# A change to a kernel

A Trainium2 kernel in Tile for eight cores. Each change is traced through the code before it is run; then its result is given, and at the end why.

## The inputs

From the reference program:

~~~python
D_MODEL = 1024
BATCH = 1
SEQ = 1024
DEPTH = 1
ML_WIDTH = D_MODEL // 2
ML_HEADS = 4
ML_HEAD_DIM = ML_WIDTH // ML_HEADS
ML_CHUNK = 128
G_WIDTH = D_MODEL // 4
G_HEADS = 4
G_HEAD_DIM = G_WIDTH // G_HEADS
G_CHUNK = 128
C_WIDTH = D_MODEL // 4
C_GROUPS = 4
CONV_WIDTH = 31
MIX_WIDTH = ML_WIDTH + G_WIDTH + C_WIDTH
P_IN = 4 * ML_WIDTH + 2 * ML_HEADS + 2 * G_WIDTH + 2 * C_WIDTH
N_EXPERTS = 16
N_GROUPS = 4
EXPERTS_PER_GROUP = N_EXPERTS // N_GROUPS
TOP_K = 2
D_EXPERT = D_MODEL // 2
DEEPNORM_ALPHA = (2.0 * DEPTH) ** 0.25
DEEPNORM_BETA = (8.0 * DEPTH) ** -0.25
LN_EPS = 1e-5
kernel_name = "hybrid_mlstm_gmlp_conv_groupmoe_deepnorm"
~~~

The reference program's inputs, by name, type and shape, before any split over the cores:

~~~text
x: bfloat16 [1, 1024, 1024]
w_in: bfloat16 [1, 1024, 3080]
b_in: bfloat16 [1, 3080]
mlstm_norm_w: bfloat16 [1, 512]
gmlp_norm_w: bfloat16 [1, 256]
gmlp_norm_b: bfloat16 [1, 256]
gmlp_ws: bfloat16 [1, 4, 128, 128]
gmlp_bs: bfloat16 [1, 4, 128]
conv_w: bfloat16 [1, 31, 256]
conv_b: bfloat16 [1, 256]
conv_norm_w: bfloat16 [1, 256]
conv_norm_b: bfloat16 [1, 256]
w_out: bfloat16 [1, 1024, 1024]
ln1_w: bfloat16 [1, 1024]
ln1_b: bfloat16 [1, 1024]
router_w: bfloat16 [1024, 16]
router_b: bfloat16 [16]
w_gate: bfloat16 [1, 16, 1024, 512]
w_up: bfloat16 [1, 16, 1024, 512]
w_down: bfloat16 [1, 16, 512, 1024]
ln2_w: bfloat16 [1, 1024]
ln2_b: bfloat16 [1, 1024]
~~~

## The kernel

This version passes the check below. Parts that the changes do not touch are left out, as marked.

~~~python
from concourse import bass, mybir
BF = mybir.dt.bfloat16
F32 = mybir.dt.float32
U32 = mybir.dt.uint32
I32 = mybir.dt.int32
ALU = mybir.AluOpType
ACTF = mybir.ActivationFunctionType
AX = mybir.AxisListType
ALPHA = 2.0 ** 0.25
GROUPS = [list(range(8))]
BIG = 1.0e30
def input_shard_spec():
    half = (None, None, None, "hbm")
    return {"w_gate": half, "w_up": half, "w_down": (None, None, "hbm", None)}
def bc(ap, shape):
    return ap.to_broadcast(shape)
def kernel(tc, ins, outs):
    build(tc, ins, outs, None)
def build(tc, ins, outs, stage):
    nc = tc.nc
    gp = nc.gpsimd
    V_, A_, T_ = nc.vector, nc.scalar, nc.tensor
    out = outs[0]
    pid_v = nc.vector.partition_id()
    lv = nc.vector.snap(pid_v // 2)
    pid_sp = nc.sync.partition_id()
    SYNC = mybir.DependencyInfo(mybir.DependencyClass.Sync, mybir.DependencyReason.DATA)
    from contextlib import ExitStack
    ctx = ExitStack()
    with ctx:
        cst = ctx.enter_context(tc.sbuf_pool(name="cst", bufs=1))
        wk = ctx.enter_context(tc.sbuf_pool(name="wk", bufs=1))
        ps = ctx.enter_context(tc.psum_pool(name="ps", bufs=6))
        py_ = ctx.enter_context(tc.psum_pool(name="py", bufs=2))
        ctx.enter_context(tc.manual_schedule())
        def psum(shape, dt=F32, name="ps"):
            return ps.tile(shape, dt, name=name, tag="ps")
        def psum_y(shape, dt=F32):
            return py_.tile(shape, dt, name="py", tag="py")
        def gate(dmas, after):
            for d in dmas:
                tc.add_manual_dep(d.ins, after.ins.name, SYNC, reason="load order")
        gmark = cst.tile([1, 16], F32, name="gmark")
        def mark_after_last(j):
            return gp.memset(gmark[:, j:j + 1], 0.0)
        st = wk.tile([128, 8, 536], BF, name="st", tag="YA")
        gr = wk.tile([128, 8, 18], F32, name="gr")
        xall = tc.dram_tile([8, 128, 1024], BF, name="xall")
        xhalf = [xall[:, :, hf * 512:(hf + 1) * 512] for hf in range(2)]
        block = ExitStack()
        cc = block.enter_context(tc.collective(replica_groups=GROUPS, shared_outs=[st[:], gr[:]] + xhalf, sems=4))
        def gather_all(j, dst, src, **kw):
            inc = cc.remote_dma_broadcast_einops(dst, src, remote_sem=cc.sems[j], **kw)
            cc.wait_inc(cc.sems[j], inc, acquire=[dst])
        wz = cst.tile([128, 512], BF, name="wz")
        V_.memset(wz[:], 0.0)
        def warm(n, ap=None):
            ap = wz[:] if ap is None else ap
            p = psum([128, 512])
            for _ in range(n):
                T_.matmul(p[:, 0:ap.shape[-1]], lhsT=wz[:, 0:128], rhs=ap, start=True, stop=True)
        idf = cst.tile([128, 128], F32, name="idf")
        idb = cst.tile([128, 128], BF, name="idb")
        gp.memset(idf[:], 0.0)
        gp.affine_select(out=idf[:], in_=idf[:], compare_op=ALU.not_equal, fill=1.0, base=0,
                         pattern=[[-1, 128]], channel_multiplier=1)
        x = ins["x"][0]
        w_in = ins["w_in"][0].rearrange("(k p) c -> p k c", p=128)
        xo = wk.tile([128, 1024], BF, name="xo")
        xh = wk.tile([32, 1024], BF, name="xh", tag="XH")
        brow = cst.tile([128, 3080], BF, name="brow")
        cw_r = cst.tile([31, 256], BF, name="cw_r")
        wif = wk.tile([128, 8, 8], BF, name="wif")
        A_.dma_start(out=cw_r[:], in_=ins["conv_w"][0])
        A_.preload_act_table_set("natural_log_exp_and_others")
        V_.memset(brow[:, 0:1540].bitcast(F32), 0.0)
        gp.memset(brow[:, 1540:3080].bitcast(F32), 0.0)
        A_.dma_start(out=wif[:], in_=w_in[:, :, 2048:2056])
        A_.dma_start(out=brow[0:1, :], in_=ins["b_in"][:, :])
        nc.sync.dma_start(out=xo[:], in_=x[bass.ds(pid_sp * 128, 128), :])
        pv = nc.sync.snap((pid_sp * 128 + 992) % 1024)
        nc.sync.dma_start(out=xh[:], in_=x[bass.ds(pv, 32), :])
        wk_ = wk.tile([128, 8, 512], BF, name="wk_", tag="A1")
        wv_ = wk.tile([128, 8, 512], BF, name="wv_", tag="A2")
        wqc = wk.tile([128, 2, 8, 512], BF, name="wqc", tag="B")
        wq_, wc_ = wqc[:, 0], wqc[:, 1]
        wgm = wk.tile([128, 8, 512], BF, name="wgm", tag="YB")
        w_out = wk.tile([128, 8, 1024], BF, name="w_out", tag="D")
        w_ov = ins["w_out"][0].rearrange("(k p) c -> p k c", p=128)
        def wload(t, c0, n=512):
            return nc.sync.dma_start(out=t, in_=w_in[:, :, c0:c0 + n])
        wload(wk_[:], 512)
        wload(wv_[:], 1024)
        cb_row = cst.tile([128, 256], BF, name="cb_row")
        gp.memset(cb_row[:], 0.0)
        nc.sync.dma_start(out=cb_row[0:1, :], in_=ins["conv_b"][:, :])
        bs_r = cst.tile([128, 128], BF, name="bs_r")
        gp.memset(bs_r[:], 0.0)
        nc.sync.dma_start(out=bs_r[0:4, :], in_=ins["gmlp_bs"][0])
        bq4 = cst.tile([128, 128], BF, name="bq4")
        gp.memset(bq4[:], 0.0)
        nc.sync.dma_start(out=bq4[0:4, :], in_=ins["b_in"][0, 0:512].rearrange("(h d) -> h d", h=4))
        wload(wq_, 0)
        wload(wc_, 2568)
        rowv = wk.tile([128, 2048], BF, name="rowv", tag="WD")
        gp.memset(rowv[:].bitcast(F32), 0.0)
        for j, k in enumerate(("ln1_w", "ln1_b")):
            nc.sync.dma_start(out=rowv[0:1, j * 1024:(j + 1) * 1024], in_=ins[k][:, :])
        onesb = cst.tile([128, 160], BF, name="onesb")
        V_.memset(onesb[:], 0.0)
        V_.memset(onesb[0:1, :], 1.0)
        onesf = cst.tile([128, 128], F32, name="onesf")
        V_.memset(onesf[:], 1.0)
        one1 = cst.tile([1, 1], F32, name="one1")
        V_.memset(one1[:], 1.0)
        epst = cst.tile([128, 1], F32, name="epst")
        V_.memset(epst[:], 1e-5 / (ALPHA * ALPHA))
        nhalf = cst.tile([128, 4], F32, name="nhalf")
        V_.memset(nhalf[:], -0.5)
        vx = wk.tile([128, 4, 130], BF, name="vx")
        V_.memset(vx[:, :, 128:130], 1.0)
        cmk = cst.tile([128, 8, 8], F32, name="cmk")
        V_.memset(cmk[:], 1.0)
        rst = cst.tile([128, 32], F32, name="rst")
        V_.memset(rst[:], 1.0)
        V_.memset(rst[:].rearrange("p (h r) -> p h r", r=8)[:, :, 0:1], 0.0)
        itf = wk.tile([128, 2, 12], F32, name="itf")
        V_.memset(itf[:], 0.0)
        warm(9)
        V_.tensor_copy(idb[:], idf[:])
        triu = cst.tile([128, 128], F32, name="triu")
        gp.affine_select(out=triu[:], in_=onesf[:], compare_op=ALU.is_ge, fill=0.0, base=0,
                         pattern=[[1, 128]], channel_multiplier=-1)
        gp.affine_select(out=cmk[:], in_=cmk[:], compare_op=ALU.is_ge, fill=0.0, base=-1,
                         pattern=[[1, 8], [-1, 8]], channel_multiplier=0)
        bigm = cst.tile([128, 128], F32, name="bigm")
        V_.tensor_scalar(bigm[:], triu[:], -BIG, BIG, ALU.mult, ALU.add)
        ida = cst.tile([128, 2, 128], BF, name="ida")
        V_.tensor_scalar(ida[:, 0], idf[:], 1.1875, None, ALU.mult)
        V_.tensor_scalar(ida[:, 1], idf[:], ALPHA - 1.1875, None, ALU.mult)
        maskr = cst.tile([128, 1, 8], F32, name="maskr")
        V_.tensor_copy(maskr[:], cmk[:, bass.ds(pid_v, 1), :])
        pen = cst.tile([128, 1, 8], F32, name="pen")
        V_.tensor_scalar(pen[:], maskr[:], BIG, -BIG, ALU.mult, ALU.add)
        def iota(shape, pattern, mult, base=0, dt=F32, name="io"):
            t = cst.tile(shape, dt, name=name)
            gp.iota(t[:], pattern=pattern, base=base, channel_multiplier=mult, allow_small_or_imprecise_dtypes=True)
            return t
        io128 = iota([128, 128], [[1, 128]], 0, dt=BF, name="io128")
        io8 = iota([128, 8], [[1, 8]], 0, name="io8")
        io9 = iota([128, 9], [[128, 9]], 0, name="io9")
        kio = iota([128, 11], [[1, 11]], 0, name="kio")
        sval = iota([128, 8], [[128, 8]], 1, name="sval")
        thr = iota([128, 11, 3], [[128, 11], [-128, 3]], 0, name="thr")
        thx = cst.tile([128, 11, 3], F32, name="thx")
        W4 = cst.tile([128, 8, 4], F32, name="W4")
        gp.iota(W4[:, :, 0:1], pattern=[[0, 8], [0, 1]], base=0, channel_multiplier=1, allow_small_or_imprecise_dtypes=True)
        gp.iota(W4[:, :, 1:2], pattern=[[128, 8], [0, 1]], base=0, channel_multiplier=0, allow_small_or_imprecise_dtypes=True)
        onesq = cst.tile([128, 128], BF, name="onesq")
        ncum = cst.tile([128, 128], BF, name="ncum")
        f16 = cst.tile([128, 16], BF, name="f16")
        foldw = cst.tile([128, 8, 128], BF, name="foldw")
        pm = {nt: cst.tile([128, 128], F32, name="pm%d" % nt) for nt in (1, 2)}
        def pool_constants():
            gp.tensor_scalar(thx[:], thr[:], 1024.0, 0.5, ALU.is_ge, ALU.mult)
            gp.tensor_tensor(thr[:], thr[:], thx[:], ALU.add)
            gp.memset(onesq[:], 1.0)
            gp.memset(ncum[:], 0.0)
            gp.affine_select(out=ncum[:], in_=ncum[:], compare_op=ALU.is_ge, fill=-1.0, base=-1,
                             pattern=[[1, 128]], channel_multiplier=-1)
        def pool_constants2():
            gp.memset(foldw[:], 0.0)
            gp.tensor_copy(f16[:], idf[:, 0:16])
            for j in range(1, 8):
                gp.tensor_tensor(f16[:], f16[:], idf[:, j * 16:(j + 1) * 16], ALU.add)
            for m in range(8):
                gp.tensor_copy(foldw[:, m, m * 16:(m + 1) * 16], f16[:])
            for nt in (1, 2):
                nq = 8 // nt
                if nt > 1:
                    gp.memset(pm[nt][:], 0.0)
                for b in range(nt):
                    q = slice(b * nq * 16, (b + 1) * nq * 16)
                    gp.tensor_scalar(pm[nt][q, q].rearrange("p (n a) -> p n a", a=16),
                                     bc(f16[q].unsqueeze(1), [nq * 16, nq, 16]), 1.0 / nq, None, ALU.mult)
        def rstd_of(var_ap, eps, n, name):
            t = wk.tile([128, n], F32, name=name)
            V_.tensor_scalar(t[:], var_ap, eps, None, ALU.add)
            gp.tensor_tensor(t[:], t[:], nhalf[:, 0:n], ALU.pow)
            return t
        cwT = cst.tile([128, 2, 31], F32, name="cwT")
        pt = psum([128, 2, 32], BF)
        for g in range(2):
            T_.transpose(pt[:, g, 0:31], cw_r[:, g * 128:(g + 1) * 128], idb[0:31, 0:31])
        A_.mul(cwT[:], pt[:, :, 0:31], 0.5)
        diag = wk.tile([128, 2, 32, 128], BF, name="diag", tag="C")
        def diag_pool(g, j0):
            n = min(4, 31 - j0)
            gp.tensor_tensor(diag[:, g, j0:j0 + n], bc(idb[:].unsqueeze(1), [128, n, 128]),
                             bc(cwT[:, g, j0:j0 + n].unsqueeze(2), [128, n, 128]), ALU.mult)
        dj = iter(range(20))
        def diag_dve(n):
            for _ in range(n):
                j = next(dj, None)
                if j is not None:
                    V_.tensor_scalar(diag[:, 1, j], idb[:], cwT[:, 1, j:j + 1], None, ALU.mult)
# ... lines 207 to 210 left out
        xT = wk.tile([128, 8, 160], BF, name="xT")
        for hf in range(2):
            pt = psum([128, 4, 160], BF)
            for j in range(4):
                k = hf * 4 + j
                T_.transpose(pt[:, j, 32:160], xo[:, k * 128:(k + 1) * 128], idb[:])
                T_.transpose(pt[:, j, 0:32], xh[:, k * 128:(k + 1) * 128], idb[0:32, 0:32])
            (V_.tensor_copy if hf == 0 else A_.copy)(xT[:, hf * 4:hf * 4 + 4, :], pt[:])
        diag_dve(8)
        pys = [psum_y([128, 512]), psum_y([128, 512])]
# ... lines 221 to 226 left out
        def bias(p, b0, n):
            T_.matmul(p[:], lhsT=onesb[:, 0:128], rhs=brow[:, b0:b0 + n], start=True, stop=False)
        bias(p_if, 2048, 8)
        def proj(p, wt, c0, n, ks=range(8)):
            for k in ks:
                T_.matmul(p[:], lhsT=xT[:, k, 32:160], rhs=wt[:, k, c0:c0 + n], start=False, stop=(k == 7))
        proj(p_if, wif, 0, 8)
        def k_mm(ks):
            for k in ks:
                T_.matmul(p_k[:], lhsT=xT[:, k, 32:160], rhs=wk_[:, k, :], start=False, stop=(k == 7))
        bias(p_k, 512, 512)
        k_mm(range(0, 4))
        ifs = wk.tile([128, 8], F32, name="ifs")
        V_.tensor_copy(ifs[:], p_if[:])
        nab = wk.tile([128, 4], F32, name="nab")
        V_.scalar_tensor_tensor(nab[:], ifs[:, 4:8], -1.0, ifs[:, 4:8], ALU.mult, ALU.min)
        ex = wk.tile([128, 4], F32, name="ex")
        A_.activation(ex[:], nab[:], ACTF.Exp)
        ln = wk.tile([128, 4], F32, name="ln")
        A_.activation(ln[:], ex[:], ACTF.Ln, bias=1.0)
        diag_dve(3)
        lf = wk.tile([128, 4], F32, name="lf")
# ... lines 249 to 254 left out
        rcol = wk.tile([128, 4], F32, name="rcol")
# ... lines 256 to 260 left out
        bg = wk.tile([128, 8], F32, name="bg")
        V_.tensor_copy(bg[:], pb[:])
        snd = wk.tile([128, 536], BF, name="snd")
# ... lines 264 to 266 left out
        ksb = wk.tile([128, 512], BF, name="ksb")
# ... lines 268 to 272 left out
        cm = wk.tile([128, 4, 128], F32, name="cm", tag="CM")
        for h in range(4):
            V_.tensor_tensor_scan(cm[:, h, :], pR[:, h, :], onesf[:], -3.0e38, ALU.max, ALU.bypass)
        wls = wk.tile([128, 4], F32, name="wls")
        V_.tensor_sub(wls[:], rcol[:], cm[:, :, 127])
        wl = wk.tile([128, 4], F32, name="wl")
        A_.activation(wl[:], wls[:], ACTF.Exp)
        V_.tensor_add(sc8[:, 0:4], bg[:, 4:8], cm[:, :, 127])
        kw = wk.tile([128, 4, 128], BF, name="kw")
# ... lines 282 to 285 left out
        kT = wk.tile([128, 4, 128], BF, name="kT")
# ... lines 287 to 289 left out
        for hf in range(2):
            pc = psum([128, 2, 130])
            for j in range(2):
                h = hf * 2 + j
                T_.matmul(pc[:, j, :], lhsT=kw[:, h], rhs=vx[:, h, :], start=True, stop=True)
            (V_.tensor_copy if hf == 0 else A_.copy)(sndv[:, hf * 2:hf * 2 + 2, :], pc[:])
        mT = wk.tile([128, 4, 128], F32, name="mT", tag="MT")
        V_.tensor_tensor(mT[:], cm[:], bc(bigm[:].unsqueeze(1), [128, 4, 128]), ALU.add)
        ET = wk.tile([128, 4, 128], F32, name="ET", tag="ET")
        def et(h):
            A_.activation(ET[:, h, :], mT[:, h, :], ACTF.Exp, bias=rcol[:, h:h + 1], scale=-1.0)
        et(0)
        et(1)
        gather_all(0, st[:], snd[:], repeat="R p f -> S p R f")
        mark = mark_after_last(0)
        rw = cst.tile([128, 8, 16], BF, name="rw")
        wo_ = wk.tile([128, 8, 512], BF, name="wo_", tag="A1")
        late = [nc.sync.dma_start(out=rw[:], in_=ins["router_w"].rearrange("(k p) e -> p k e", p=128))]
        def vload(key, n):
            t = cst.tile([128, n], BF, name="v_" + key)
            src = ins[key][:].unsqueeze(0) if key == "router_b" else ins[key][:, :]
            late.append(nc.sync.dma_start(out=t[:], in_=bc(src, [128, n])))
            return t[:]
        cnw, cnb = vload("conv_norm_w", 256), vload("conv_norm_b", 256)
        ws_r = cst.tile([128, 4, 128], BF, name="ws_r")
        late.append(nc.sync.dma_start(out=ws_r[:], in_=ins["gmlp_ws"][0].rearrange("h t s -> t h s")))
        gp.affine_select(out=ws_r[:], in_=ws_r[:], compare_op=ALU.is_ge, fill=0.0, base=0,
                         pattern=[[0, 4], [-1, 128]], channel_multiplier=1)
        late.append(wload(wgm[:], 2056))
        gnw, gnb = vload("gmlp_norm_w", 256), vload("gmlp_norm_b", 256)
        mnw, rb_t = vload("mlstm_norm_w", 512), vload("router_b", 16)
        late.append(wload(wo_[:], 1536))
        late.append(nc.sync.dma_start(out=w_out[:, 4:8], in_=w_ov[:, 4:8]))
        late.append(nc.sync.dma_start(out=w_out[:, 0:4], in_=w_ov[:, 0:4]))
        l1w, l1b = vload("ln1_w", 1024), vload("ln1_b", 1024)
        gate(late, mark)
        V_.tensor_copy(kT[:], ptk[:])
        diag_dve(31)
        rmax = wk.tile([128, 4], F32, name="rmax")
        rscr = wk.tile([128, 128], F32, name="rscr", tag="RT0")
# ... lines 330 to 337 left out
        qT = wk.tile([128, 4, 128], BF, name="qT")
# ... lines 339 to 342 left out
        hc = wk.tile([128, 1024], BF, name="hc", tag="HC")
        cT = wk.tile([128, 2, 160], BF, name="cT")
# ... lines 345 to 349 left out
        def conv_proj(g):
            for j in (1, 0):
                c0 = j * 256 + g * 128
                for k in range(8):
                    T_.matmul(pab[g][j][:], lhsT=wc_[:, k, c0:c0 + 128], rhs=xT[:, k, :], start=False, stop=(k == 7))
            th = wk.tile([128, 160], F32, name="th%d" % g)
            A_.activation(th[:], pab[g][1][:], ACTF.Tanh, scale=0.5)
            return th
        def conv_glu(g, th):
            V_.scalar_tensor_tensor(cT[:, g, :], th[:], 1.0, pab[g][0][:], ALU.add, ALU.mult)
            V_.tensor_scalar(cT[:, g, 0:32], cT[:, g, 0:32], maskr[:, 0, 0:1], None, ALU.mult)
# ... lines 361 to 365 left out
        PT = wk.tile([128, 4, 128], BF, name="PT")
        V_.tensor_tensor(PT[:], pS[:], ET[:], ALU.mult)
        th1 = conv_proj(1)
        nloc = wk.tile([128, 4, 130], F32, name="nloc")
# ... lines 370 to 387 left out
        l1c = cst.tile([128, 16], BF, name="l1c")
# ... lines 389 to 392 left out
        wsT = cst.tile([128, 4, 128], BF, name="wsT")
        ag = st[:, :, 520:536].bitcast(F32)
        am = wk.tile([128, 4, 8], F32, name="am")
        gm = wk.tile([128, 4, 8], F32, name="gm")
        mrb = bc(maskr[:], [128, 4, 8])
        V_.tensor_tensor(gm[:], ag[:, :, 4:8].rearrange("p r h -> p h r"), mrb, ALU.mult)
        gsc = wk.tile([128, 32], F32, name="gsc")
# ... lines 400 to 406 left out
        M = wk.tile([128, 4], F32, name="M")
# ... lines 408 to 410 left out
        wt = wk.tile([128, 4, 8], F32, name="wt")
        A_.activation(wt[:], am[:], ACTF.Exp)
        mm = wk.tile([128, 4], F32, name="mm")
        V_.tensor_tensor(mm[:], rmax[:], M[:], ALU.max)
        f12 = wk.tile([128, 3, 4], F32, name="f12")
# ... lines 416 to 418 left out
        sst = wk.tile([128, 8, 4, 130], BF, name="sst", tag="A2")
# ... lines 420 to 430 left out
        rwx = cst.tile([128, 8, 16], F32, name="rwx")
        gp.tensor_tensor(rwx[:], rw[:], bc(l1c[:, 0:8].unsqueeze(2), [128, 8, 16]), ALU.mult)
        proj(p_g, wgm, 0, 512)
        bst2 = wk.tile([128, 6], F32, name="bst2")
        V_.bn_stats(bst2[:], pcv[:])
        mv2 = wk.tile([128, 2], F32, name="mv2")
        V_.bn_aggr(mv2[:], bst2[:])
        rsc = rstd_of(mv2[:, 1:2], 1e-5, 1, "rsc")
        c1 = wk.tile([128, 256], F32, name="c1", tag="MT")
        V_.scalar_tensor_tensor(c1[:], pcv[:], mv2[:, 0:1], cnw, ALU.subtract, ALU.mult)
        V_.scalar_tensor_tensor(c1[:], c1[:], rsc[:], cnb, ALU.mult, ALU.add)
        ug = wk.tile([128, 512], F32, name="ug", tag="XH")
        c2 = wk.tile([128, 256], F32, name="c2", tag="RR")
# ... lines 444 to 447 left out
        num = wk.tile([128, 4, 130], F32, name="num")
        zb = wk.tile([128, 256], BF, name="zb")
        bst = wk.tile([128, 6], F32, name="bst")
        mv = wk.tile([128, 2], F32, name="mv")
        z1 = wk.tile([128, 256], F32, name="z1", tag="RT0")
        pns = []
        for hf in range(2):
            pn = psum([128, 2, 130])
            for j in range(2):
                h = hf * 2 + j
                for r in range(8):
                    T_.matmul(pn[:, j, :], lhsT=qT[:, h, :], rhs=sst[:, r, h, :], start=(r == 0), stop=(r == 7))
            pns.append(pn)
        def numer(hf):
            for j in range(2):
                h = hf * 2 + j
                V_.scalar_tensor_tensor(num[:, h, :], pns[hf][:, j, :], f12[:, 1, h:h + 1], nloc[:, h, :],
                                        ALU.mult, ALU.add)
# ... lines 466 to 481 left out
        hT = wk.tile([128, 8, 128], BF, name="hT", tag="HT")
        hTl = wk.tile([128, 2, 128], BF, name="hTl")
# ... lines 484 to 493 left out
        hbf = wk.tile([128, 256], F32, name="hbf", tag="ET")
        V_.tensor_tensor(hbf[:], pz[:].rearrange("p h d -> p (h d)"), ug[:, 0:256], ALU.mult)
        og = wk.tile([128, 512], F32, name="og")
        A_.copy(hc[:, 512:768], hbf[:])
        hlo = wk.tile([128, 256], BF, name="hlo")
        gp.tensor_tensor(hlo[:], hbf[:], hc[:, 512:768], ALU.subtract)
        A_.activation(og[:], p_o[:], ACTF.Tanh, scale=0.5)
        den = wk.tile([128, 4], F32, name="den")
        V_.scalar_tensor_tensor(den[:], num[:, :, 128], -1.0, num[:, :, 128], ALU.mult, ALU.max)
        bs4 = wk.tile([128, 4, 6], F32, name="bs4")
        mv4 = wk.tile([128, 4, 2], F32, name="mv4")
        rden = wk.tile([128, 4], F32, name="rden")
# ... lines 506 to 513 left out
        vs = wk.tile([128, 4], F32, name="vs")
# ... lines 515 to 517 left out
        ogm = wk.tile([128, 512], F32, name="ogm", tag="MT")
        V_.scalar_tensor_tensor(ogm[:], og[:], 1.0, mnw, ALU.add, ALU.mult)
        ha = wk.tile([128, 4, 128], F32, name="ha", tag="CM")
# ... lines 521 to 526 left out
        def outproj(parts, stop=False, ns=(0, 1)):
            for n in ns:
                c = slice(n * 512, (n + 1) * 512)
                for i, (l, k) in enumerate(parts):
                    T_.matmul(pys[n][:], lhsT=l, rhs=w_out[:, k, c], start=False, stop=(stop and i == len(parts) - 1))
# ... lines 532 to 540 left out
        cs = cst.tile([128, 2, 16], F32, name="cs")
# ... lines 542 to 556 left out
        st1 = wk.tile([128, 2, 6], F32, name="st1")
        rsb = wk.tile([128, 1024], F32, name="rsb", tag="A1")
# ... lines 559 to 561 left out
        mv1 = wk.tile([128, 2], F32, name="mv1")
        V_.bn_aggr(mv1[:], st1[:].rearrange("p a b -> p (a b)"))
        rs1 = rstd_of(mv1[:, 1:2], 1e-5, 1, "rs1")
        x1 = wk.tile([128, 1024], F32, name="x1", tag="RT0")
        x1b = wk.tile([128, 1024], BF, name="x1b", tag="XB")
        def ln1(n, step):
            c = slice(n * 512, (n + 1) * 512)
            if step == 0:
                V_.scalar_tensor_tensor(x1[:, c], rsb[:, c], mv1[:, 0:1], l1w[:, c], ALU.subtract, ALU.mult)
            else:
                V_.scalar_tensor_tensor(x1b[:, c], x1[:, c], rs1[:], l1b[:, c], ALU.mult, ALU.add)
        def send_x1(hf):
            gather_all(1 + hf, xhalf[hf], x1b[:, hf * 512:(hf + 1) * 512], repeat="R p f -> S R p f", exact_deps=True)
            return mark_after_last(1 + 4 * hf)
        ln1(0, 0)
        nb1 = wk.tile([128, 1], F32, name="nb1")
# ... lines 578 to 581 left out
        wgu = wk.tile([128, 4, 8, 512], BF, name="wgu")
        wd = wk.tile([128, 4, 2, 1024], BF, name="wd", tag="WD")
# ... lines 584 to 586 left out
        def eload(e):
            g, w = divmod(e, 3)
            if w == 0:
                return nc.sync.dma_start(out=wgu[:, g, :, 0:256], in_=wgv[g, bass.ds(lsp, 1)].squeeze(0))
            if w == 1:
                return nc.sync.dma_start(out=wgu[:, g, :, 256:512], in_=wuv[g, bass.ds(lsp, 1)].squeeze(0))
            return nc.sync.dma_start(out=wd[:, g], in_=wdv[g, bass.ds(lsp, 1)].squeeze(0))
        for e in range(5):
            gate([eload(e)], mark)
        rT = wk.tile([128, 8, 128], F32, name="rT", tag="A2")
# ... lines 597 to 602 left out
            if hf == 0:
                warm(2)
        A_.activation(x1[:, 512:1024], rsb[:, 512:1024], ACTF.Identity, bias=nb1[:], scale=rs1[:])
        gp.tensor_tensor(x1[:, 512:1024], x1[:, 512:1024], l1w[:, 512:1024], ALU.mult)
        gp.tensor_tensor(x1b[:, 512:1024], x1[:, 512:1024], l1b[:, 512:1024], ALU.add)
        pl = psum([128, 16])
        for k in range(8):
            T_.matmul(pl[:], lhsT=rT[:, k, :], rhs=rwx[:, k], start=(k == 0), stop=(k == 7))
        sg = wk.tile([128, 16], F32, name="sg")
        V_.scalar_tensor_tensor(sg[:], pl[:], rs1[:], cs[:, 1], ALU.mult, ALU.add)
        A_.activation(sg[:], sg[:], ACTF.Sigmoid)
        sel = wk.tile([128, 4, 4], F32, name="sel")
        nc.vector.tensor_tensor(sel[:].rearrange("p a b -> p (a b)"), sg[:], rb_t, ALU.add)
        selp = sel[:].rearrange("p g (a b) -> p g a b", b=2)
        hl = wk.tile([128, 2, 4, 2], F32, name="hl")
        nc.vector.tensor_tensor(hl[:, 0], selp[:, :, :, 0], selp[:, :, :, 1], ALU.max)
        nc.vector.tensor_tensor(hl[:, 1], selp[:, :, :, 0], selp[:, :, :, 1], ALU.min)
        m4 = wk.tile([128, 4, 4], F32, name="m4")
        nc.vector.tensor_tensor(m4[:, 0], hl[:, 0, :, 0], hl[:, 0, :, 1], ALU.min)
        nc.vector.tensor_tensor(m4[:, 1], hl[:, 1, :, 0], hl[:, 1, :, 1], ALU.max)
        nc.vector.tensor_tensor(m4[:, 2], hl[:, 0, :, 0], hl[:, 0, :, 1], ALU.max)
        nc.vector.tensor_tensor(m4[:, 1], m4[:, 0], m4[:, 1], ALU.max)
        nc.vector.tensor_tensor(m4[:, 3], m4[:, 1], m4[:, 2], ALU.add)
        oh = wk.tile([128, 4, 4], F32, name="oh")
        nc.vector.tensor_tensor(oh[:], sel[:], bc(m4[:, 1].unsqueeze(2), [128, 4, 4]), ALU.is_ge)
        gmx = wk.tile([128, 1], F32, name="gmx")
        nc.vector.reduce_max(gmx[:], m4[:, 3], axis=AX.X)
        eq = wk.tile([128, 4], F32, name="eq")
        nc.vector.tensor_scalar(eq[:], m4[:, 3], gmx[:], None, ALU.is_equal)
        nc.vector.tensor_tensor(oh[:].rearrange("p a b -> p (a b)"), oh[:].rearrange("p a b -> p (a b)"), sg[:], ALU.mult)
        ceq = wk.tile([128, 4], F32, name="ceq")
        nc.vector.tensor_tensor_scan(ceq[:], eq[:], eq[:], 0.0, ALU.add, ALU.bypass)
        gtx = wk.tile([128, 18], F32, name="gtx")
        fl4 = gtx[:, 16:18].bitcast(BF)
        nc.vector.scalar_tensor_tensor(fl4, ceq[:], 1.0, eq[:], ALU.is_equal, ALU.mult)
        nc.vector.tensor_tensor(gtx[:, 0:16].rearrange("p (a b) -> p a b", b=4), oh[:],
                                bc(fl4.unsqueeze(2), [128, 4, 4]), ALU.mult)
        gather_all(3, gr[:], gtx[:], repeat="R p f -> S p R f")
        mark_x1 = send_x1(1)
        gate([eload(5)], mark_x1)
        block.close()
        A_.preload_act_table_set("silu_and_others")
        ind = gr[:, :, 16:18].bitcast(BF).rearrange("p r g -> p g r")
        pc = psum([128, 2, 4, 8])
        T_.matmul(pc[:, 1], lhsT=onesq[:], rhs=ind, start=True, stop=True)
        T_.matmul(pc[:, 0], lhsT=ncum[:], rhs=ind, start=True, stop=True)
        S = wk.tile([128, 32], F32, name="S")
        V_.tensor_tensor_scan(S[:], pc[:, 1].rearrange("p g r -> p (g r)"), rst[:], 0.0, ALU.add, ALU.bypass)
        q1 = wk.tile([128, 4, 8], F32, name="q1")
        q1f = q1[:].rearrange("p g r -> p (g r)")
        V_.tensor_tensor(q1f, S[:], pc[:, 0].rearrange("p g r -> p (g r)"), ALU.add)
        V_.tensor_tensor(q1[:], q1[:], ind, ALU.mult)
        pos = wk.tile([128, 8], I32, name="pos")
        with nc.allow_low_precision(reason="small integers"):
            V_.reduce_sum(pos[:], q1[:].rearrange("p g r -> p r g"), axis=AX.X)
        Bv = S[:].rearrange("p (g r) -> p g r", r=8)[:, 0:3, 7]
        ub = wk.tile([128, 8], I32, name="ub")
        V_.tensor_scalar(ub[:], pos[:], 127, None, ALU.bitwise_and)
        ge = wk.tile([128, 8, 9], F32, name="ge")
        V_.tensor_tensor(ge[:], bc(pos[:].unsqueeze(2), [128, 8, 9]), bc(io9[:].unsqueeze(1), [128, 8, 9]), ALU.is_ge)
        OHhi = wk.tile([128, 8, 8], F32, name="OHhi")
        gp.tensor_tensor(OHhi[:], ge[:, :, 0:8], ge[:, :, 1:9], ALU.subtract)
        V = wk.tile([128, 8, 4, 8], BF, name="V")
        gp.tensor_tensor(V[:, :, 0:2], bc(OHhi[:].unsqueeze(2), [128, 8, 2, 8]),
                         bc(W4[:, :, 0:2].unsqueeze(3), [128, 8, 2, 8]), ALU.mult)
        OHlo = wk.tile([128, 8, 128], BF, name="OHlo", tag="MT")
        for (a, b) in ((0, 4), (4, 8)):
            V_.tensor_tensor(OHlo[:, a:b], bc(io128[:].unsqueeze(1), [128, b - a, 128]),
                             bc(ub[:, a:b].unsqueeze(2), [128, b - a, 128]), ALU.is_equal)
        pinv = psum([128, 2, 8])
        for r in range(8):
            for q in range(2):
                T_.matmul(pinv[:, 0], lhsT=OHlo[:, r, :], rhs=V[:, r, q], start=(r == 0 and q == 0),
                          stop=(r == 7 and q == 1))
        warm(7)
        nb = wk.tile([128, 11, 3], F32, name="nb")
        V_.tensor_tensor(nb[:], thr[:], bc(Bv.unsqueeze(1), [128, 11, 3]), ALU.is_gt)
        idx = wk.tile([128, 8], U32, name="idx")
        V_.tensor_copy(idx[:], pinv[:, 0])
        xsh = [wk.tile([128, 4, 1024], BF, name="xs%d" % i, tag="A%d" % (i + 1)) for i in range(2)]
        xrows = xall.rearrange("r p f -> (r p) f")
        for t in range(8):
            gp.indirect_dma_start(out=xsh[t // 4][:, t % 4, :], out_offset=None, in_=xrows,
                                  in_offset=bass.IndirectOffsetOnAxis(ap=idx[:, t:t + 1], axis=0))
            if 1 <= t < 7:
                markg = gp.memset(gmark[:, t + 8:t + 9], 0.0)
                gate([eload(t + 5)], markg)
        l2p = {}
        for nt in (1, 2):
            nq, w = 8 // nt, 128 * nt
            l2p[nt] = []
            for k in ("ln2_w", "ln2_b"):
                t = cst.tile([128, w], BF, name="%s_%d" % (k, nt))
                for m in range(8):
                    n = m % nq
                    gate([nc.sync.dma_start(out=t[m * 16:(m + 1) * 16, :],
                                            in_=bc(ins[k][:, n * w:(n + 1) * w], [16, w]))], markg)
                l2p[nt].append(t)
        gl = wk.tile([128, 8], F32, name="gl")
        grl = gr[:, :, 0:16].rearrange("p r (g l) -> p r g l", l=4)
        V_.reduce_sum(gl[:], grl[:, :, :, bass.ds(lv, 1)].rearrange("p r g l -> p r (g l)"), axis=AX.X)
        gsm = wk.tile([128, 8], F32, name="gsm")
        V_.reduce_sum(gsm[:], gr[:, :, 0:16], axis=AX.X)
        til, grp = itf[:, 0, 0:11], itf[:, 1, 0:11]
        V_.reduce_sum(grp, nb[:], axis=AX.X)
        V_.tensor_scalar(gsm[:], gsm[:], ALPHA, None, ALU.mult)
        V_.tensor_sub(til, kio[:], grp)
        V_.reciprocal(gsm[:], gsm[:])
        V_.tensor_tensor(gl[:], gl[:], gsm[:], ALU.mult)
        glb = wk.tile([128, 8], BF, name="glb")
        V_.tensor_copy(glb[:], gl[:])
        V_.tensor_copy(W4[:, :, 2], glb[:])
        iti = wk.tile([1, 2, 12], I32, name="iti")
        V_.tensor_copy(iti[:], itf[0:1])
        V_.tensor_sub(W4[:, :, 3], gl[:], W4[:, :, 2])
        sg3 = wk.tile([128, 8, 3], F32, name="sg3")
        V_.tensor_tensor(sg3[:], bc(sval[:].unsqueeze(2), [128, 8, 3]), bc(Bv.unsqueeze(1), [128, 8, 3]), ALU.is_ge)
        V_.tensor_tensor(V[:, :, 2:4], bc(OHhi[:].unsqueeze(2), [128, 8, 2, 8]),
                         bc(W4[:, :, 2:4].unsqueeze(3), [128, 8, 2, 8]), ALU.mult)
        gid = wk.tile([128, 8], F32, name="gid")
        V_.reduce_sum(gid[:], sg3[:], axis=AX.X)
        k1 = wk.tile([128, 11, 8], F32, name="k1")
        k2 = wk.tile([128, 11, 8], F32, name="k2")
        V_.tensor_tensor(k1[:], bc(til.unsqueeze(2), [128, 11, 8]), bc(io8[:].unsqueeze(1), [128, 11, 8]), ALU.is_equal)
        V_.tensor_tensor(k2[:], bc(grp.unsqueeze(2), [128, 11, 8]), bc(gid[:].unsqueeze(1), [128, 11, 8]), ALU.is_equal)
        V_.tensor_tensor(k1[:], k1[:], k2[:], ALU.mult)
        xsT = wk.tile([128, 8, 8, 128], BF, name="xsT", tag="D")
        y = wk.tile([128, 8, 1024], BF, name="y", tag="B")
        def load_tile(t):
            for hf in range(2):
                pt = psum([128, 4, 128], BF)
                for j in range(4):
                    k = hf * 4 + j
                    T_.transpose(pt[:, j, :], xsh[t // 4][:, t % 4, k * 128:(k + 1) * 128], idb[:])
                (V_.tensor_copy if hf == 0 else A_.copy)(xsT[:, t, hf * 4:hf * 4 + 4, :], pt[:])
            ydst, ysrc = y[:, t, :], xsh[t // 4][:, t % 4, :]
            if t < 2:
                V_.tensor_scalar(ydst, ysrc, 0.125, None, ALU.mult)
            else:
                gp.tensor_scalar(ydst, ysrc, 0.125, None, ALU.mult)
        regs = {}
        def load_regs(i):
            regs[i] = [T_.value_load(iti[0:1, 0, i:i + 1], min_val=max(0, i - 3), max_val=min(i, 7))]
        def load_yregs(i):
            regs[i].append(V_.value_load(iti[0:1, 0, i:i + 1], min_val=max(0, i - 3), max_val=min(i, 7)))
        def gate_up(i):
            th_, gh_ = min(i, 7) + 1, min(i, 3) + 1
            if i in (0, 10):
                tr, gr_ = (0, 0) if i == 0 else (7, 3)
                ltile = xsT[:, tr]
                lw = wgu[:, gr_]
                lwd = wd[:, gr_]
            else:
                tr = regs[i][0]
                gr_ = i - tr
                ltile = xsT[:, 0:th_][:, bass.ds(tr, 1)].squeeze(1)
                lw = wgu[:, 0:gh_][:, bass.ds(gr_, 1)].squeeze(1)
                lwd = wd[:, 0:gh_][:, bass.ds(gr_, 1)].squeeze(1)
            p = psum([128, 512])
            for k in range(8):
                T_.matmul(p[:], lhsT=ltile[:, k, :], rhs=lw[:, k, :], start=(k == 0), stop=(k == 7))
            sl = wk.tile([128, 256], F32, name="sl", tag=("RR", "MT")[i % 2])
            A_.activation(sl[:], p[:, 0:256], ACTF.Silu)
            hd = wk.tile([128, 256], BF, name="hd", tag="HD%d" % (i % 2))
            V_.tensor_tensor(hd[:], sl[:], p[:, 256:512], ALU.mult)
            return hd, lwd
        def turn(i, hd, lwd):
            pt = psum([128, 2, 128], BF)
            for j in range(2):
                T_.transpose(pt[:, j, :], hd[:, j * 128:(j + 1) * 128], idb[:])
            hdT = wk.tile([128, 2, 128], BF, name="hdT", tag="HT%d" % (i % 2))
            A_.copy(hdT[:], pt[:])
            return hdT, lwd
        def down(i, hd, lwd):
            pys = []
            for n in range(2):
                py = psum_y([128, 512])
                for j in range(2):
                    T_.matmul(py[:], lhsT=hd[:, j, :], rhs=lwd[:, j, n * 512:(n + 1) * 512],
                              start=(j == 0), stop=(j == 1))
                pys.append(py)
            lo, hi = max(0, i - 3), min(i, 7)
            for n in range(2):
                c = slice(n * 512, (n + 1) * 512)
                dst = y[:, 0 if i == 0 else 7, c] if i in (0, 10) else \
                    y[:, lo:hi + 1][:, bass.ds(regs[i][1] - lo, 1), c].squeeze(1)
                V_.scalar_tensor_tensor(dst, pys[n][:], gk[:, i:i + 1], dst, ALU.mult, ALU.add)
        orr = wk.tile([128, 8, 1024], BF, name="orr", tag="C")
        pieces = ((0, 2), (2, 2), (4, 2), (6, 1), (7, 1))
        yb = [wk.tile([128, 256], BF, name="yr%d" % q) for q in range(2)]
        yb.append(wk.tile([128, 2, 1024], BF, name="yr2", tag="A1"))
        yr34 = wk.tile([128, 2, 1024], BF, name="yr34", tag="A2")
        yb += [yr34[:, 0:1], yr34[:, 1:2]]
        odst = [orr[:, t0:t0 + nt].rearrange("p b f -> p (b f)") for (t0, nt) in pieces]
        end = {}
        def pull_y(q):
            t0, nt = pieces[q]
            dst, src = yb[q][:], y[:, t0:t0 + nt].rearrange("p b f -> p (b f)")
            with tc.collective(replica_groups=GROUPS, shared_outs=[dst], shared_ins=[src], sems=1) as cc:
                (rs,) = cc.sems
                inc = cc.remote_dma_broadcast_einops(dst, src, remote_sem=rs, reduce="R (S a) (m f) -> S (m a) f",
                                                     op=ALU.add, sizes={"m": 8}, exact_deps=True)
                cc.wait_inc(rs, inc, acquire=[dst], acquire_for_writing=[src])
        def open_end():
            end["block"] = ExitStack()
            end["cc"] = end["block"].enter_context(
                tc.collective(replica_groups=GROUPS, shared_outs=[yb[2][:], yb[3], yb[4]] + odst, sems=8))
        def share(j, dst, src, **kw):
            cc = end["cc"]
            inc = cc.remote_dma_broadcast_einops(dst, src, remote_sem=cc.sems[j], exact_deps=True, **kw)
            cc.wait_inc(cc.sems[j], inc, acquire=[dst])
        def push_y(q):
            t0, nt = pieces[q]
            share(q + 3, yb[q][:] if q == 2 else yb[q], y[:, t0:t0 + nt], rearrange="R (S a) b c -> S (R a) b c")
        lnp = {}
        def fold(q):
            t0, nt = pieces[q]
            nq, w = 8 // nt, 128 * nt
            py = psum([128, w])
            for m in range(8):
                b, n = divmod(m, nq)
                T_.matmul(py[:], lhsT=foldw[:, m, :], rhs=yb[q][:, b, n * w:(n + 1) * w],
                          start=(m == 0), stop=(m == 7))
            lnp[q] = py
        def stats(q):
            mvz = wk.tile([128, 2], F32, name="mvz%d" % q)
            if q >= 2:
                py, w = lnp[q], 128 * pieces[q][1]
                junk = wk.tile([128, 256], F32, name="junk", tag="RR")
                A_.activation(junk[:, 0:w], py[:], ACTF.Identity, scale=1.0 / w, accum_out=mvz[:, 0:1])
                A_.activation(junk[:, 0:w], py[:], ACTF.Square, scale=w ** -0.5, accum_out=mvz[:, 1:2])
                lnp[q] = py, mvz
                return
            py = yb[q]
            st2 = wk.tile([128, 6], F32, name="st2%d" % q)
            V_.bn_stats(st2[:], py[:])
            V_.bn_aggr(mvz[:], st2[:])
            V_.scalar_tensor_tensor(mvz[:, 1:2], mvz[:, 0:1], mvz[:, 0:1], mvz[:, 1:2], ALU.mult, ALU.add)
            lnp[q] = py, mvz
        def combine(q):
            py, mvz = lnp[q]
            pq = psum([128, 2])
            T_.matmul(pq[:], lhsT=pm[pieces[q][1]][:], rhs=mvz[:], start=True, stop=True)
            lnp[q] = py, pq
        def finish_a(q):
            t0, nt = pieces[q]
            w = 128 * nt
            py, pq = lnp[q]
            rs2 = wk.tile([128, 1], F32, name="rs2%d" % q)
            V_.tensor_scalar(rs2[:], pq[:, 0:1], pq[:, 0:1], pq[:, 1:2], ALU.mult, ALU.subtract)
            if q < 1:
                V_.tensor_scalar(rs2[:], rs2[:], -1.0, 1e-5 / (ALPHA * ALPHA), ALU.mult, ALU.add)
                gp.tensor_tensor(rs2[:], rs2[:], nhalf[:, 0:1], ALU.pow)
            else:
                A_.activation(rs2[:], rs2[:], ACTF.Sqrt, scale=-1.0, bias=epst[:])
            r2 = wk.tile([128, w], F32, name="r2%d" % q, tag=("RT0", "ET")[q % 2])
            V_.scalar_tensor_tensor(r2[:], py[:], pq[:, 0:1], l2p[nt][0][:], ALU.subtract, ALU.mult)
            lnp[q] = rs2, r2
        def finish_b(q):
            t0, nt = pieces[q]
            rs2, r2 = lnp[q]
            ob = wk.tile([128, 128 * nt], BF, name="ob%d" % q, tag=("XB", "HC", "XB", "HC", "HT0")[q])
            if q >= 1:
                V_.reciprocal(rs2[:], rs2[:])
            V_.scalar_tensor_tensor(ob[:], r2[:], rs2[:], l2p[nt][1][:], ALU.mult, ALU.add)
            share(q, odst[q], ob[:], repeat="R (m a) f -> S (R a) (m f)", sizes={"a": 16})
        sc = []
        def scatter(q, tiles=None):
            t0, nt = pieces[q]
            for t in tiles or range(t0, t0 + nt):
                d = gp.indirect_dma_start(out=out[0], out_offset=bass.IndirectOffsetOnAxis(ap=idx[:, t:t + 1], axis=0),
                                          in_=orr[:, t, :], in_offset=None)
                for o in sc:
                    tc.declare_no_dep(d.ins, o.ins, reason="rows are distinct")
                sc.append(d)
        load_regs(1)
        load_regs(2)
        load_tile(0)
        prev = None
        for i in range(11):
            cur = gate_up(i)
            if i == 0:
                load_tile(1)
                pgs = psum([128, 8])
                for r in range(8):
                    for q in range(2):
                        T_.matmul(pgs[:], lhsT=OHlo[:, r, :], rhs=V[:, r, 2 + q], start=(r == 0 and q == 0),
                                  stop=(r == 7 and q == 1))
                gs = wk.tile([128, 8], F32, name="gs")
                V_.tensor_copy(gs[:], pgs[:])
                V_.tensor_tensor(k1[:], k1[:], bc(gs[:].unsqueeze(1), [128, 11, 8]), ALU.mult)
                gk = wk.tile([128, 11], F32, name="gk")
                V_.reduce_sum(gk[:], k1[:], axis=AX.X)
            if 1 <= i < 7:
                load_tile(i + 1)
            if 1 <= i < 8:
                load_regs(i + 2)
            if 1 <= i < 10:
                load_yregs(i)
            if i == 9:
                finish_b(0)
                stats(1)
            if prev is not None:
                down(i - 1, *prev)
            if i == 8:
                combine(0)
            if i in (5, 7):
                pull_y((i - 5) // 2)
            if i == 5:
                pool_constants2()
            if i == 7:
                open_end()
            if i == 8:
                finish_a(0)
            if i == 9:
                push_y(2)
                scatter(0)
            if i == 10:
                push_y(3)
            prev = turn(i, *cur)
            if i == 7:
                stats(0)
        A_.preload_act_table_set("sqrt_and_others")
        down(10, *prev)
        push_y(4)
        combine(1)
        finish_a(1)
        finish_b(1)
        fold(2)
        stats(2)
        fold(3)
        stats(3)
        combine(2)
        finish_a(2)
        finish_b(2)
        scatter(1, (2,))
        combine(3)
        fold(4)
        stats(4)
        finish_a(3)
        finish_b(3)
        scatter(1, (3,))
        combine(4)
        finish_a(4)
        finish_b(4)
        scatter(2)
        scatter(3)
        scatter(4)
        end["block"].close()
def store_debug(nc, out, t):
    nc.sync.dma_start(out=out[0, 0:128, :], in_=t[:])
~~~

## The check

Each version is built for the chip and then run in the instruction-level simulator with its race detector on. The run must end, and the outputs must be finite and agree with the reference within bounds. A version can fail by a data race, a semaphore race, a deadlock, NaN or inf, wrong values, a read of memory that it has not written, or a refusal by the build. The simulator fills memory that was never written with NaN and refuses most reads of bytes that still belong to an earlier tile. Tile gives a tile its slot at its first write; tiles of one tag take their slots in the order in which the code first writes them, while other ready work may be reordered; a deadlock over slots is found when the kernel is built. The race detector takes semaphore waits and drains, with what follows from them, as order. Queue order serves between TensorE's matmuls and transposes, except in the row-tile case below; on another engine it does not order a compute instruction's write after an earlier compute instruction's read, whatever the distance. It also counts as data races, when nothing orders them, two engines on one PSUM bank and 32-partition quadrant, reads included; two matmuls from different row tiles of one tiling mode into one bank and quadrant; and two Pool instructions in which different Q7 cores both read or both write the same 16 partitions, the cores being counted from each operand's start partition. A wait on an engine's compute instruction covers its earlier compute instructions. Most reads of SBUF or PSUM bytes last written under another tensor's name are refused, padding included.

## Change 1, to the kernel above

~~~diff
--- before.py
+++ after.py
@@ -1,4 +1,5 @@
 from concourse import bass, mybir
+from concourse.libnrt import PhysicalAddress, get_dma_mask_from_physical, logical_to_physical_core_id
 BF = mybir.dt.bfloat16
 F32 = mybir.dt.float32
 U32 = mybir.dt.uint32
@@ -795,6 +796,31 @@
         yb += [yr34[:, 0:1], yr34[:, 1:2]]
         odst = [orr[:, t0:t0 + nt].rearrange("p b f -> p (b f)") for (t0, nt) in pieces]
         end = {}
+        def to_rank0(j, q, src):
+            cc = end["cc"]
+            t0, nt = pieces[q]
+            nq, w = 8 // nt, 128 * nt
+            for arm in tc.SwitchCoreId([mybir.EngineType.Pool]):
+                rank = arm.logical % 8
+                phys = [logical_to_physical_core_id(arm.logical - rank + r, arm.node_id_4, trn_type="TRN2")
+                        for r in range(8)]
+                masks = [get_dma_mask_from_physical(p, phys[0]) for p in phys]
+                engines = [[e for e in range(16) if m >> e & 1] for m in masks]
+                share_of = [len(e) // 8 for e in engines]
+                to = PhysicalAddress.from_phys(phys[0])
+                sends = []
+                for m in range(8):
+                    b, n = divmod(m, nq)
+                    mine = engines[rank][m * share_of[rank]:(m + 1) * share_of[rank]]
+                    sends.append(bass.RemoteDMATransfer(
+                        dma_engine_mask=sum(1 << e for e in mine),
+                        srcs=[src[m * 16:(m + 1) * 16, :]],
+                        dsts=[bass.Dst(orr[rank * 16:(rank + 1) * 16, t0 + b, n * w:(n + 1) * w], rid=to.rid,
+                                       pnc=to.pnc, write_sem=cc.sems[j].sem)],
+                        alu_op=bass.HOSTGEN_ALU_COPY))
+                cc.remote_dma_fused(sends)
+                if rank == 0:
+                    cc.wait_inc(cc.sems[j], 8 * sum(share_of), acquire=[odst[q]])
         def pull_y(q):
             t0, nt = pieces[q]
             dst, src = yb[q][:], y[:, t0:t0 + nt].rearrange("p b f -> p (b f)")
@@ -865,7 +891,10 @@
             if q >= 1:
                 V_.reciprocal(rs2[:], rs2[:])
             V_.scalar_tensor_tensor(ob[:], r2[:], rs2[:], l2p[nt][1][:], ALU.mult, ALU.add)
-            share(q, odst[q], ob[:], repeat="R (m a) f -> S (R a) (m f)", sizes={"a": 16})
+            if q == 0:
+                share(q, odst[q], ob[:], repeat="R (m a) f -> S (R a) (m f)", sizes={"a": 16})
+            else:
+                to_rank0(q, q, ob[:])
         sc = []
         def scatter(q, tiles=None):
             t0, nt = pieces[q]
~~~

### Trace

1. The diff, hunk by hunk.
 - Import hunk: adds `PhysicalAddress`, `get_dma_mask_from_physical` and `logical_to_physical_core_id`. It touches no buffer.
 - `to_rank0(j, q, src)`: a Pool-side `SwitchCoreId`. Each arm builds eight `RemoteDMATransfer`s from `src` (`ob`, tags HC, XB, HT0) into `orr` (tag C), signalling `cc.sems[j]`. A `wait_inc` stands under `if rank == 0`.
 - `finish_b` hunk: `q == 0` keeps `share(...)`, while q = 1..4 call `to_rank0(q, q, ob[:])`. The `scatter` calls are unchanged.

2. Layout of the destination. The old form was `"R (m a) f -> S (R a) (m f)"` with a = 16: block m of sender R lands at partitions R*16..R*16+15, flat columns m*w..m*w+w.
 - q = 1: t0 = 2, nt = 2, nq = 4, w = 256. m = 0 gives b, n = 0, 0 and `orr[.., 2, 0:256]`. m = 3 gives `orr[.., 2, 768:1024]`. m = 4 gives b = 1, n = 0 and `orr[.., 3, 0:256]`. m = 7 gives `orr[.., 3, 768:1024]`. Flat, m = 4 starts at 1024 = 4*256, which agrees.
 - q = 4: t0 = 7, nt = 1, nq = 8, w = 128. m = 7 gives `orr[.., 7, 896:1024]`.
 - Source `src[m*16:(m+1)*16, :]` is [16, w] and the destination slice is [16, w]. Eight senders by 16 partitions cover all 128. On rank 0 the layout is the old one.

3. Does each slice of the engine list stay non-empty? `share_of = len(e) // 8`. With 16 bits set, m = 0 takes entries 0:2, m = 3 takes 6:8 and m = 7 takes 14:16. With 8 bits set, each m takes one. Fewer than 8 bits would give an empty mask. The mask returned for each pair of cores is not in the printed lines, so this remains open.

4. Semaphore count on rank 0. Sender r makes 8 transfers on `share_of[r]` engines each. If every engine posts one increment, the total is 8 * sum(share_of), exactly the constant in `cc.wait_inc(cc.sems[j], 8 * sum(share_of), acquire=[odst[q]])`. The Trainium skill, under "Why a DMA increments its semaphore by 16 and not by 1", has each participating engine's last descriptor post a +1 after that engine's data. For the remote form the printed lines do not fix this, but the constant is consistent with it. Indices j = 1..4 each serve one piece. `push_y(2..4)` calls `share(q + 3, ...)`, so j = 5, 6, 7, and `share(0, ...)` uses 0. Eight semaphores, no overlap.

5. Can a rank hang? Ranks 1..7 have no wait on semaphores 1..4, and nobody increments those semaphores there, since every `Dst` carries `to` = rank 0's rid and pnc. Rank 0 waits for sends from all ranks, and each rank issues its sends before the next piece. `push_y(2)`, `push_y(3)` and `push_y(4)` still go to all ranks and precede `fold` of their pieces. No rank waits for a message that is no longer sent, so there is no cycle here.

6. Who writes `orr` on ranks 1..7? The writers are the piece 0 `share(0, odst[0], ...)`, whose `R`/`S` pattern delivers to every rank and fills `orr[:, 0:2]`, and `to_rank0`. In `to_rank0` every destination is on `phys[0]`. So on rank 3, for instance, nothing writes `orr[:, 2]` through `orr[:, 7]`. No other line printed writes `orr`. `open_end` lists `odst` in `shared_outs`, which names them as destinations without putting data there.

7. Who reads `orr` on ranks 1..7? `scatter` has no rank test:
 `d = gp.indirect_dma_start(out=out[0], ..., in_=orr[:, t, :], in_offset=None)`.
 - `scatter(0)` at i == 9: tiles 0 and 1, written on every rank by piece 0.
 - `scatter(1, (2,))` after `finish_b(2)`: reads `orr[:, 2, :]`, 128 partitions by 1024 bf16.
 - Then tile 3, tiles 4 and 5 by `scatter(2)`, tile 6 by `scatter(3)` and tile 7 by `scatter(4)`.
 On rank 0 each read follows a Pool `wait_inc`. On the seven other ranks the same instruction runs over bytes that no transfer reached.

8. What lies in those bytes? `orr` is [128, 8, 1024] BF: 8*1024*2 = 16384 bytes per partition, tag "C". The earlier holder is `diag`, [128, 2, 32, 128] BF: 2*32*128*2 = 16384 bytes, the same slot. Tile 2 is bytes 4096..6143, which is `diag[:, 0, 16]` to `diag[:, 0, 23]` at 256 bytes each. These are among the conv taps, j below 31. Their visible writers are `diag_pool` and `diag_dve`; the `diag_pool` calls themselves are in lines left out. Either they hold `diag` data under another tensor's name or they were never written. Both are refused by the check's rules. Tile 3 ends at byte 8191 and includes `diag[:, 0, 31]` (7936..8191), which the helpers never write, since `n = min(4, 31 - j0)` stops at 30.

9. Could the read be excused because only rank 0's output matters? The scatter still executes on all eight cores. Nothing in `scatter` or around its call selects rank 0, and the read itself is what is refused, before any output comparison. Were it let through, finite `diag` values would reach `out` on seven cores.

10. Reuse of `ob`. `ob1` uses HC and `ob3` uses HC; `ob0` and `ob2` use XB; `ob4` uses HT0. On ranks 1..7 no `wait_inc` follows the send of `ob1`, so the write of `ob3` in `finish_b(3)` depends on how `remote_dma_fused` reports the end of its local reads. That is not printed, so this is a possible race only. In the code's order it also comes later: `scatter(1, (2,))` stands before `finish_b(3)`. The piece 0 send of `ob0` keeps its `share` with a wait, so `ob2` meets the old pattern.

11. Operands. The Pool engine issues transfers on SBUF sources and SBUF destinations, with no PSUM. Source and destination are both BF, so no cast. Partition starts are multiples of 16 for DMA, and each access pattern takes its partitions from dim 0. No illegal operand appears. SBUF use does not grow.

12. Weighing. The layout and counts on rank 0 close. The engine masks and the `ob1` to `ob3` reuse are open possibilities. The certain fault is independent of schedule: on ranks 1..7 `orr[:, 2:8]` gets no data, yet `scatter(1, (2,))` reads tile 2 there, whose slot last held `diag`. It also comes before the possible reuse race in the code's order. The forecast is a refused read of bytes that still belong to another tile or were never written. Less likely is that the read slips through and shows as wrong values.

Verdict before the run: it reads memory that it has not written, or goes out of bounds (chance of passing: 8 in 100).

### Result

The version read memory that it had not written, or went out of bounds.

~~~text
concourse.bass_interp.WorkerFailure: Worker process crashed during simulation: 2 (exit code 1), 3 (exit code 1), 4 (exit code 1), 5 (exit code 1), 6 (exit code 1), 7 (exit code 1), 8 (exit code 1)
Worker 2 raised RuntimeError: Attempt to read data for sbuf tensor orr_1120 (id: 175) accessed memory that's potentially conflicting with
- diag_234 (line 197, id: 55)
(The other workers' errors are in this exception's `raised`, and on stderr.)
~~~

## Trying a fix

Steps 7 and 8 found this fault. Workers 2 to 8 are ranks 1 to 7; `orr_1120` is read by `scatter` while its bytes still belong to `diag_234`. The repair tried here confines all scatters of pieces 1 to 4 to rank 0, the only receiver.

~~~diff
--- before.py
+++ after.py
@@ -899,4 +899,11 @@
         def scatter(q, tiles=None):
             t0, nt = pieces[q]
+            if q > 0:
+                for arm in tc.SwitchCoreId([mybir.EngineType.Pool]):
+                    if arm.logical % 8 == 0:
+                        for t in tiles or range(t0, t0 + nt):
+                            gp.indirect_dma_start(out=out[0], out_offset=bass.IndirectOffsetOnAxis(ap=idx[:, t:t + 1], axis=0),
+                                                  in_=orr[:, t, :], in_offset=None)
+                return
             for t in tiles or range(t0, t0 + nt):
                 d = gp.indirect_dma_start(out=out[0], out_offset=bass.IndirectOffsetOnAxis(ap=idx[:, t:t + 1], axis=0),
~~~

Ranks 1 to 7 no longer read tiles 2 to 7, while rank 0 still waits for its announced counts. Scatters in arms keep Tile's write order instead of declaring independence. Risks are empty arms, a remote count or mask that the first fault hid, reuse of `ob1` by `ob3`, and a check that compares outputs of every rank. No space is added. Chance of passing: 62 in 100.

The patched version passed the check.

The run confirms that guarding pieces 1 to 4 closes the refused read; the patched version was not run on a chip. The patch cures the fault and keeps the sends to rank 0. Ranks 1 to 7 leave those rows of their own `out` unwritten, which the check accepts. It adds more order than needed: the guarded branch drops `declare_no_dep`, though "rows are distinct", so overlap between those scatters is given up.

## Why change 1 failed

The deciding rule is the check's: most reads of SBUF or PSUM bytes last written under another tensor's name are refused, and the read by `scatter` is one of them. `cc.wait_inc` under `if rank == 0` only declares a count, and the join pads the other arms to the largest, so on ranks 1 to 7 the wait of `scatter` was met although nothing had filled its source. Before the change, `share` pushed each piece to every rank. On a chip (not run), the failing version would likely scatter leftovers into those ranks' own `out`, while rank 0's data arrives.

The trace in hindsight. The forecast was right. Steps 6 to 8 decided it.

Step 5, "Ranks 1..7 have no wait on semaphores 1..4": in the failing version `scatter` follows the join, which pads their arms up to rank 0's total, and it waits for that.
Step 7, "each read follows a Pool `wait_inc`": that call executes nothing; the scatter itself waits.
Step 8, "visible writers are `diag_pool` and `diag_dve`": tile 2 is `diag[:, 0, 16]` to `diag[:, 0, 23]`, and `diag_dve` writes only `diag[:, 1, j]`.
Step 9, "finite `diag` values": tile 3 includes `diag[:, 0, 31]`, which no printed helper writes.
Step 10, "keeps its `share` with a wait": that `wait_inc` has `acquire=[dst]`, so it orders no later write of `ob`. The missing `wait_inc` on ranks 1 to 7 therefore changes nothing for the reuse of `ob1` by `ob3`.

The patched version keeps the lines behind the masks of step 3, the counts of step 4 and the `ob1` to `ob3` reuse of step 10; its pass shows no fault from them in the simulator.

To carry over. When a push to all cores becomes a push to one, check every later read of the destination that still runs on the other cores, and name who writes those bytes there under that tensor's name.
